# A change to a kernel

A Trainium2 kernel in Tile. Each change is traced through the code before it is run; then its result is given, and at the end why.

## The inputs

From the reference program:

~~~python
D_MODEL = 1024
BATCH = 1
SEQ = 512
DEPTH = 1
HEAD_DIM = 64
ATTN_HEADS = 8
DILATION_GROUPS = ((128, 1), (512, 4), (2048, 16))
N_GROUPS = len(DILATION_GROUPS)
ATTN_WIDTH = ATTN_HEADS * HEAD_DIM
QKV_WIDTH = N_GROUPS * ATTN_WIDTH
BLOCK = 128
ROPE_THETA = 10000.0
NEG_INF = -1e30
SSM_GROUP = 16
SSM_GROUPS = 32
SSM_WIDTH = SSM_GROUP * SSM_GROUPS
SSM_STATE = 64
DT_MIN = 1e-3
DT_MAX = 1e-1
N_BRANCH = 2
IN_WIDTH = 3 * QKV_WIDTH + SSM_WIDTH + N_BRANCH * D_MODEL
D_FF = -(-(8 * D_MODEL) // (3 * 256)) * 256
DN_ALPHA = (2.0 * DEPTH) ** 0.25
DN_BETA = (8.0 * DEPTH) ** -0.25
LN_EPS = 1e-5
kernel_name = "dilated_attn_s5_gated_hybrid_deepnorm"
~~~

The reference program's inputs, by name, type and shape:

~~~text
x: float32 [1, 512, 1024]
w_in: float32 [1, 1024, 7168]
b_gate: float32 [1, 2, 1024]
w_attn_br: float32 [1, 512, 1024]
w_ssm_br: float32 [1, 512, 1024]
w_out: float32 [1, 1024, 1024]
ssm_a_re: float32 [1, 32, 64]
ssm_a_im: float32 [1, 32, 64]
ssm_log_dt: float32 [1, 32]
ssm_b_re: float32 [1, 32, 64, 16]
ssm_b_im: float32 [1, 32, 64, 16]
ssm_c_re: float32 [1, 32, 16, 64]
ssm_c_im: float32 [1, 32, 16, 64]
ssm_d: float32 [1, 512]
w_glu: float32 [1, 512, 1024]
ln1_g: float32 [1, 1024]
ln1_b: float32 [1, 1024]
w_ff_gate: float32 [1, 1024, 2816]
w_ff_up: float32 [1, 1024, 2816]
w_ff_down: float32 [1, 2816, 1024]
ln2_g: float32 [1, 1024]
ln2_b: float32 [1, 1024]
~~~

## The kernel

This version passes the check below. Parts that the changes do not touch are left out, as marked.

~~~python
import math
from collections import deque
from contextlib import ExitStack
import numpy as np
import concourse.bass as bass
import concourse.tile as tile
from concourse import mybir
F32 = mybir.dt.float32
F32R = mybir.dt.float32r
I32 = mybir.dt.int32
AF = mybir.ActivationFunctionType
ALU = mybir.AluOpType
# ... lines 13 to 16 left out
NTT = S // P
DFF = 2816
NFF = DFF // P
# ... lines 20 to 39 left out
TOKENS = np.arange(S).reshape(128, 4).T.reshape(-1)
# ... lines 41 to 46 left out
        self.eng, self.ops = eng, deque()
# ... lines 48 to 67 left out
class Weights:
# ... lines 69 to 75 left out
        self.jobs, self.loads, self.after, self.extra = {}, {}, None, None
    def add(self, src, k, slot=None):
        self.units.append((src, k, slot))
# ... lines 79 to 100 left out
    def split(self):
# ... lines 102 to 107 left out
        self.flush()
# ... lines 109 to 121 left out
    def flush(self):
        if self.after:
            self.after()
            self.after = None
    def release(self):
        slot = self.held.popleft()
        if slot[0] is None and not self.extra_ok(slot[1]):
            return
        self.free.append(slot)
        self.split()
def emit(ctx, tc, i, out):
# ... lines 133 to 149 left out
    def split(hi, lo, src, scale=None):
        if scale is None:
            act.copy(hi, src)
            dve.tensor_tensor(lo, src, hi.bitcast(F32), op=ALU.subtract)
        else:
            act.mul(hi, src, scale)
            dve.scalar_tensor_tensor(lo, src, scale, hi.bitcast(F32), op0=ALU.mult, op1=ALU.subtract)
# ... lines 157 to 166 left out
    pa = ctx.enter_context(tc.tile_pool(name="pa", bufs=1))
# ... lines 168 to 188 left out
    for n in range(2, N_GLU, 2):
# ... lines 190 to 192 left out
        elif kind == "g":
# ... lines 194 to 259 left out
    def ts(o, a, s1, op0, s2=None, op1=None, eng=dve):
        if s2 is None:
            eng.tensor_scalar(o, a, s1, None, op0=op0)
        else:
            eng.tensor_scalar(o, a, s1, s2, op0=op0, op1=op1)
    def stt(o, a, s1, b, op0, op1, eng=dve):
        eng.scalar_tensor_tensor(o, a, s1, b, op0=op0, op1=op1)
    def tt(o, a, b, op, eng=dve):
        eng.tensor_tensor(o, a, b, op=op)
    def nearest(o, a, scale, eng):
        ts(o, a, scale, ALU.mult, eng=eng)
        ts(o, o, RND, ALU.add, eng=eng)
        ts(o, o, RND, ALU.subtract, eng=eng)
# ... lines 273 to 279 left out
        ts(w4, w1, 0.5, ALU.mult, eng=eng)
        stt(w2, w1, 2.12194440e-4, w2, ALU.mult, ALU.add, eng=eng)
        ts(w4, w4, RND, ALU.add, eng=eng)
        ts(w3, w2, 1.9875691500e-4, ALU.mult, eng=eng)
        ts(w4, w4, RND, ALU.subtract, eng=eng)
        stt(w3, w3, 1.3981999507e-3, w2, ALU.add, ALU.mult, eng=eng)
        tt(w5, w1, w4, ALU.subtract, eng=eng)
        stt(w3, w3, 8.3334519073e-3, w2, ALU.add, ALU.mult, eng=eng)
        ts(wi, w4, 127.0, ALU.add, 8388608.0, ALU.mult, eng=eng)
        stt(w3, w3, 4.1665795894e-2, w2, ALU.add, ALU.mult, eng=eng)
        ts(wj, w5, 127.0, ALU.add, 8388608.0, ALU.mult, eng=eng)
        stt(w3, w3, 1.6666665459e-1, w2, ALU.add, ALU.mult, eng=eng)
        stt(w3, w3, 5.0000001201e-1, w2, ALU.add, ALU.mult, eng=eng)
        tt(w3, w3, w2, ALU.mult, eng=eng)
        stt(w3, w3, 1.0, w2, ALU.add, ALU.add, eng=eng)
        tt(w3, w3, wi.bitcast(F32), ALU.mult, eng=eng)
        tt(o, w3, wj.bitcast(F32), ALU.mult, eng=eng)
# ... lines 297 to 304 left out
        tt(y2, y, y, ALU.mult, eng=r0)
# ... lines 306 to 311 left out
        tt(s, s, y, ALU.mult, eng=r0)
        stt(c, c, -0.5, y2, ALU.add, ALU.mult, eng=r0)
        tt(s, s, y, ALU.add, eng=r0)
        ts(c, c, 1.0, ALU.add, eng=r0)
# ... lines 316 to 328 left out
        tt(so, q0, s, ALU.mult, eng=late)
        tt(co, q0, c, ALU.mult, eng=late)
        tt(p0, q2, c, ALU.mult, eng=late)
        tt(p1, q2, s, ALU.mult, eng=late)
        tt(so, so, p0, ALU.add, eng=late)
        tt(co, co, p1, ALU.subtract, eng=late)
        tt(so, so, q1, ALU.mult, eng=late)
        tt(co, co, q1, ALU.mult, eng=late)
        return so, co
    def cmul(eng, dst_r, dst_i, ar, ai, br, bi, t0, t1):
        eng.tensor_tensor(dst_r, ar, br, op=ALU.mult)
        eng.tensor_tensor(t0, ai, bi, op=ALU.mult)
        eng.tensor_tensor(dst_i, ar, bi, op=ALU.mult)
        eng.tensor_tensor(t1, ai, br, op=ALU.mult)
        eng.tensor_tensor(dst_r, dst_r, t0, op=ALU.subtract)
        eng.tensor_tensor(dst_i, dst_i, t1, op=ALU.add)
# ... lines 345 to 363 left out
    tt(den, are, are, ALU.mult, eng=lb)
    tt(w0, aim, aim, ALU.mult, eng=lb)
# ... lines 366 to 368 left out
    tt(den, den, w0, ALU.add, eng=lb)
    lb.reciprocal(den, den)
    late.interleave(la, lb)
    tt(er, are, dtt, ALU.mult, eng=late)
    tt(dtt, aim, dtt, ALU.mult, eng=late)
    exp16(er, er, la)
    so, co = sincos16(dtt, [la])
    tt(ar1, er, co, ALU.mult, eng=late)
    tt(ai1, er, so, ALU.mult, eng=late)
    ts(w1, ar1, -1.0, ALU.add, eng=la)
    tt(w2, ai1, aim, ALU.mult, eng=la)
    tt(ci, ai1, are, ALU.mult, eng=la)
    tt(cr, w1, are, ALU.mult, eng=la)
    tt(w3, w1, aim, ALU.mult, eng=la)
    tt(cr, cr, w2, ALU.add, eng=la)
    tt(ci, ci, w3, ALU.subtract, eng=la)
    tt(cr, cr, den, ALU.mult, eng=la)
    tt(ci, ci, den, ALU.mult, eng=la)
# ... lines 387 to 396 left out
        ts(bgate, bgate, 0.5, ALU.mult, eng=eng)
# ... lines 398 to 538 left out
    def scan():
        s0, s1 = ssm["s", 0], ssm["s", 1]
        ca_, cb_ = (zt[:, 256 * j : 256 * (j + 1)].rearrange("p (g b) -> p g b", g=NGP) for j in range(2))
        mr, mi, mn = (bc(z, 16) for z in (a4[:, 0, :, 1], a4[:, 1, :, 1], neg[:, 0]))
        for s in range(1, 8):
            for cur, x0, m0, x1, m1 in ((s0, s0, mr, s1, mn), (s1, s1, mr, s0, mi)):
# ... lines 545 to 777 left out
    def merge_pair(hp):
# ... lines 779 to 785 left out
        if hp % 2 == 0:
            flush()
# ... lines 788 to 811 left out
    def split_y(q):
# ... lines 813 to 815 left out
        src = ssm["ych"].rearrange("p (q t) -> p q t", q=4)
        split(*(z[:, q, :] for z in gluin["y"]), src[:, q, :], 0.5)
# ... lines 818 to 864 left out
    def load_norm():
# ... lines 866 to 868 left out
        xn.append(home("g2", "lnb").rearrange("p (e d) -> p e d", e=2))
        sp.dma_start(xn[2], i["ln1"].unsqueeze(0).broadcast_to([P, 2, D]))
    def flush():
        while pending:
            pending.pop(0)()
# ... lines 874 to 905 left out
    def sum_x(n):
        h1, h2 = forms_x[0], forms_x[1]
        dst, src, add = ((h1[:, 0:4], h1[:, 0:4], xk(1, 0)), (h2[:, 0:4], h2[:, 0:4], xk(1, 1)),
                         (h2[:, 4:8], h1[:, 0:4], xk(1, 1)), (h1[:, 4:8], h2[:, 4:8], xk(0, 1)))[n]
        act.mul(dst, src, -1.0)
        pool.dma_start(dst, add, accum_op=ALU.add)
    def split_x(n):
# ... lines 913 to 919 left out
        src = (h1[:, 0:4], h2[:, 4:8], h2[:, 0:4], h1[:, 4:8])[n]
        two_steps(src, hi, lo)
    def two_steps(src, hi, lo):
        act.copy(hi, src)
        w.flush()
        w.after = lambda: tt(lo, src, hi.bitcast(F32), ALU.subtract)
# ... lines 926 to 938 left out
    def load_quad(j, b):
# ... lines 940 to 943 left out
        elif j < len(QUADS):
            c = slice(1024 * (b % 2), 1024 * (b % 2) + 1024)
            sp.dma_start(qr[r][:, c], i["w_quad"][j, r][:, c])
        elif b in (1, 3):
# ... lines 948 to 950 left out
    def prepare_quad(j, n):
        if n in (5, 6, 4):
            w.flush()
        a11, a12, a21, a22 = (qr[m // 2][:, 1024 * (m % 2) : 1024 * (m % 2) + 1024] for m in range(4))
# ... lines 955 to 959 left out
        if n == 5:
            tt(a21, a21, a22, ALU.add)
        elif n == 6:
            tt(a21, a21, a11, ALU.subtract)
            load_quad(j + 1, 0)
        elif n == 4:
            tt(a12, a12, a21, ALU.subtract)
            tt(a21, a22, a21, ALU.subtract)
        src = {1: a11, 5: a21, 6: a21, 2: a12, 7: a21, 3: a12, 4: a22}[n]
        act.copy(hi, src)
        w.flush()
        def rest():
            tt(lo, src, hi.bitcast(F32), ALU.subtract)
            if n in (7, 3, 4):
                load_quad(j + 1, {7: 2, 3: 1, 4: 3}[n])
        w.after = rest
# ... lines 976 to 983 left out
    def prepare_v():
        n, u = vleft.popleft()
        a11, a12, a21, a22 = (vraw[b][:, 1024 * u : 1024 * u + 1024] for b in range(4))
# ... lines 987 to 989 left out
        two_steps({1: a11, 2: a12, 5: a21, 6: a11, 3: a12, 7: a21, 4: a22}[n], hi, lo)
        if n == 5:
            tt(a11, a21, a11, ALU.subtract)
        elif n == 6:
            tt(a12, a12, a11, ALU.subtract)
        elif n == 3:
            tt(a21, a22, a11, ALU.subtract)
# ... lines 997 to 1009 left out
    def v_product(n, u):
        key = {1: "x", 6: "x", 7: "x", 4: "x", 2: "y", 5: "z", 3: "z"}[n]
        first = n in (1, 2, 5) and u == 0
        if first:
            vbank[key] = [bank(b, f"v{key}{b}") for b in {"x": (0, 7), "y": (1, 2), "z": (5, 6)}[key]]
        ws, xs = vops.pop((n, u)), forms_x["f"][n]
        for m, (p_, q_) in enumerate(((0, 0), (0, 1), (1, 0))):
            for e in range(2):
                for kk in range(2):
                    pe.matmul(vbank[key][e], xs[p_][:, 2 * u + kk, 128 * e : 128 * e + 128], ws[q_][:, kk, :],
                              start=(first and kk == m == 0), stop=(kk == 1 and m == 2), skip_group_check=True)
    def v_evict(n):
        for e in range(2):
# ... lines 1023 to 1026 left out
            elif n == 2:
                tt(dst(1, 0), dst(1, 0), y, ALU.add)
            elif n == 5:
                act.copy(dst(2, 1), z)
            elif n == 6:
                act.copy(dst(1, 1), x)
            elif n == 3:
                tt(dst(1, 1), dst(1, 1), z, ALU.add)
            elif n == 7:
# ... lines 1036 to 1045 left out
    def quad_bank(j, key):
        return bank({"x": 2 - 2 * (j % 2), "y": 2 * (j % 2), "z": 1}[key], f"q{key}{j}")
    def quad_product(j, n):
        key = {1: "x", 6: "x", 7: "x", 4: "x", 2: "y", 5: "z", 3: "z"}[n]
        first = n in (1, 2, 5)
        if first:
            qbank[key] = quad_bank(j, key)
        d = qbank[key]
# ... lines 1054 to 1060 left out
    def quad_out(j, f, h, src):
        g, un = QUADS[j]
        cs, src = slice(256 * h, 256 * h + 256), src.rearrange("p (e t) -> p e t", e=2)
        if g is None:
            if (f, h) == (0, 0):
                gate_home(3, 4, "gt")
            for e in range(2):
                ch = 12 + 2 * e + f
                act.activation(gts[3][:, 2 * e + f, cs], src[:, e, :], AF.Tanh, bias=bgate[:, ch : ch + 1], scale=0.5)
# ... lines 1070 to 1075 left out
        tt(dst[:, :, cs], src, c, ALU.mult)
        tt(z[:, :, cs], src, r, ALU.mult)
        if (f, h) in ((0, 1), (1, 0)):
            turn_half(dst, z)
    def quad_evict(j, n):
# ... lines 1081 to 1083 left out
        elif n == 1 and QUADS[j][0] is None:
# ... lines 1085 to 1090 left out
        elif n == 2:
            tt(s[1], s[1], y, ALU.add)
            quad_out(j, 0, 0, s[1])
        elif n == 7:
            tt(s[5], s[5], x, ALU.add)
            quad_out(j, 1, 1, s[5])
        elif n == 3:
# ... lines 1098 to 1112 left out
    for n in range(4, N_GLU):
# ... lines 1114 to 1118 left out
        elif kind == "v":
# ... lines 1120 to 1124 left out
        w.release()
        run_fill(n + 0.5)
    w.flush()
    for g in (1, 2):
        vs[g] = home((3, "g1", 0)[g], f"v{g}").rearrange("p (b c) -> p b c", b=4)
    for n, m in enumerate(VORDER):
        for u in range(2):
            now = VQ_AT + 8 * (n + u / 2) / 7
            if any(k <= now for k in fill):
                w.flush()
# ... lines 1135 to 1139 left out
            w.release()
    def extra(name, _):
        return home(X_HOMES[w.extra_quad], name, F32R)
    for j in range(len(QUADS)):
        for m, n in enumerate(QORDER):
            now = QUAD_AT + 4 * j + 4 * m / 7
            if any(k <= now for k in fill):
                w.flush()
# ... lines 1148 to 1158 left out
            w.release()
# ... lines 1160 to 1163 left out
    for n in range(4):
# ... lines 1165 to 1175 left out
        flush()
        split(gh_[:, n, :], gl_[:, n, :], th, 0.5)
        w.release()
        run_fill(OFF + N_GLU + n + 0.5)
    mx = act_pair("mix")
    for n in range(8):
        ws = w.views[N_BR + n]
        src = (gh_, gl_) if n < 4 else (merged["h"], merged["l"])
        bs = [brs(f"b{n}{c}") for c in range(2)]
        def part(c, ks):
            co = slice(128 * c, 128 * c + 128)
            for k in ks:
                mm3(bs[c], (ws[0][:, k, co], ws[1][:, k, co]), (src[0][:, k, :], src[1][:, k, :]), k == 0, k == 3)
        part(0, range(3))
        part(1, range(3))
        part(0, (3,))
        run_fill(OFF + N_BR + n)
        part(1, (3,))
        ts_ = [(2 * (n % 4) + c, *(gts[2 * j + n % 4 // 2][:, (2 * n + c) % 4, :] for j in range(2))) for c in range(2)]
        for c, (ch, t0, t1) in enumerate(ts_):
            if n < 4:
                stt(t1, t1, 1.0, bs[c], ALU.add, ALU.mult)
            else:
                stt(t0, t0, 1.0, bs[c], ALU.add, ALU.mult)
                tt(t0, t0, t1, ALU.add)
                act.mul(kslice(mx, ch)[0], t0, 0.5)
        flush()
        if n >= 4:
            for ch, t0, _ in ts_:
                hi, lo = kslice(mx, ch)
                stt(lo, t0, 0.5, hi.bitcast(F32), ALU.mult, ALU.subtract)
        w.release()
        run_fill(OFF + N_BR + n + 0.5)
    pa_ctx.close()
    pb = ctx.enter_context(tc.tile_pool(name="pb", bufs=1))
    bt = ctx.enter_context(tc.tile_pool(name="bt", bufs=2))
    w.free.extend((pb, n) for n in range(3, 5))
    lnb = xn[2]
    hns = [home(4 + j, f"hn{j}").rearrange("p (t d) -> p t d", t=2) for j in range(2)]
    hn = [hns[t // 2][:, t % 2, :] for t in range(NTT)]
    epsb = bt.tile([P, 1], F32, name="epsb", bufs=1)
    pool.memset(epsb, -0.5)
    def rstd(mv):
        ts(mv[:, 2:3], mv[:, 1:2], EPS, ALU.add)
        pool.tensor_tensor(mv[:, 3:4], mv[:, 2:3], epsb, op=ALU.pow)
    def norm_first(z, mv, ln, cs):
        stt(z[:, cs], z[:, cs], mv[:, 0:1], ln[:, 0, cs], ALU.subtract, ALU.mult)
    def norm_second(z, mv, ln, cs):
        stt(z[:, cs], z[:, cs], mv[:, 3:4], ln[:, 1, cs], ALU.mult, ALU.add)
    halves = [slice(512 * e, 512 * e + 512) for e in range(2)]
    def normalize(z, mv, ln):
        for cs in halves:
            norm_first(z, mv, ln, cs)
        for cs in halves:
            norm_second(z, mv, ln, cs)
    def normalize_shared(z, mv, ln, between=None):
        nm = bt.tile([P, 1], F32, tag="nm", name="nm")
        lo, hi = halves
        norm_first(z, mv, ln, lo)
        if between:
            between()
        stt(nm, mv[:, 0:1], -1.0, mv[:, 3:4], ALU.mult, ALU.mult)
        norm_second(z, mv, ln, lo)
        act.activation(z[:, hi], z[:, hi], AF.Identity, bias=nm, scale=mv[:, 3:4])
        pool.tensor_tensor(z[:, hi], z[:, hi], ln[:, 0, hi], op=ALU.mult)
        pool.tensor_tensor(z[:, hi], z[:, hi], ln[:, 1, hi], op=ALU.add)
    bst1 = [bt.tile([P, 2, 6], F32, name=f"bsta{t}", bufs=1) for t in range(NTT)]
    hp_ = tuple([home(h, f"h{n}{j}", F32R).rearrange("p (k t) -> p k t", k=4) for j, h in enumerate(hs)] for n, hs in (("h", (7, 8)), ("l", ("g1", 1))))
    ht = []
    NPR = NFF // 2
    ra, rb = {}, {}
    def load_a(j):
        z = wp.tile([P, 2048], F32, tag="wraw", name=f"ra{j}", bufs=2)
        if j < NPR:
            ra[j] = z
            sp.dma_start(z, i["w_gu"][2 * j])
        else:
            load_dn(z, 1, j - NPR)
    def load_b(j):
        z = home(("g0", 2)[j % 2], f"rb{j}")
        if j < NPR:
            rb[j] = z
            sp.dma_start(z, i["w_gu"][2 * j + 1])
        else:
            load_dn(z, 0, j - NPR)
    dn = {}
    def load_dn(z, block, q):
        dn[block, q] = z
# ... lines 1264 to 1285 stand in the diff
            tt(lo, src, hi.bitcast(F32), ALU.subtract)
            if n == 7:
                load_a(j + 2)
# ... lines 1289 to 1296 stand in the diff
        ws = w.views[N_OUT + n]
        for k in range(2):
            kk = 2 * (n % 4) + k
            mm3(d, kslice(mx, kk, slice(128 * t, 128 * t + 128)), (ws[0][:, k, :], ws[1][:, k, :]), kk == 0, kk == KT - 1)
    def wo_out(d, t, e):
        cs = slice(512 * e, 512 * e + 512)
        stt(hn[t][:, cs], xn[t // 2][:, t % 2, cs], ALPHA, d, ALU.mult, ALU.add)
        dve.bn_stats(bst1[t][:, e, :], hn[t][:, cs])
    hturn = ring(4, 5, 6, 7)
    def turn_h(t):
        z = hn[t]
        tsl = slice(128 * t, 128 * t + 128)
        if t % 2 == 0:
            ht.append(home((0, "g3")[t // 2], f"ht{t // 2}").rearrange("p (k t) -> p k t", k=KT))
        for j in range(2):
            b = hturn(f"hb{t}{j}")
            for e in range(4):
                k = 4 * j + e
                pe.transpose(b[:, 128 * e : 128 * e + 128], z[:, 128 * k : 128 * k + 128], ident)
            bv = b.rearrange("p (e c) -> p e c", e=4)
            full = ht[t // 2][:, 4 * j : 4 * j + 4, 128 * (t % 2) : 128 * (t % 2) + 128]
            act.copy(full, bv)
            act.copy(hp_[0][j][:, :, tsl], bv)
            tt(hp_[1][j][:, :, tsl], full, hp_[0][j][:, :, tsl].bitcast(F32), ALU.subtract)
    od = [bank(4 + t, f"wo0{t}") for t in range(NTT)]
    for n in range(4):
        for t in range(NTT):
            wo_mm(od[t], n, t)
        if n < 3:
            w.release()
            if n < 2:
                w.split()
    for t in range(NTT):
        wo_out(od[t], t, 0)
    od = [bank(t, f"wo1{t}") for t in range(NTT)]
# ... lines 1332 to 1343 stand in the diff
        if t < 2:
            normalize_shared(hn[t], mvs[t], lnb)
            w.split()
    normalize(hn[3], mvs[3], lnb)
    w.split()
    hdr = dr.tile([P, NTT, D], F32, name="hdr")
    FF_HOMES = ("act", "g2", 0, "g3", 4, 5)
    ffs = {}
    def ff_at(f, n):
        if f // 4 not in ffs:
            h = FF_HOMES[f // 4]
            z = ap_.tile([P, 2048], F32, tag="act", name=f"ff{f // 4}") if h == "act" else home(h, f"ff{f // 4}")
            ffs[f // 4] = z.rearrange("p (h f t) -> p h f t", h=2, f=4)
        return ffs[f // 4][:, :, f % 4 : f % 4 + n, :]
    sums = home(6, "sums").rearrange("p (n c) -> p n c", n=2)
    quad = home(3, "quad").rearrange("p (c e t) -> p c e t", c=4, e=2)
    for j in (0, 1):
        load_b(j)
    psb = {}
    def product(j, n):
# ... lines 1364 to 1369 stand in the diff
        wh, wl = ops.pop((j, n))
        mh, ml = forms[n]
        for m, (p_, q_) in enumerate(((wh, mh), (wh, ml), (wl, mh))):
            for e in range(2):
                for k in range(4):
                    c = d[:, 256 * e : 256 * e + 256]
                    pe.matmul(c, p_[:, e, k, :], q_[:, k, :], start=(b is not None and e == k == m == 0),
                              stop=(k == 3 and m == 2), skip_group_check=True)
    snaps = bt.tile([P, 3, 512], F32, tag="snaps", name="snaps", bufs=1)
    snap = {n: snaps[:, e] for e, n in enumerate("156")}
    def quarter(c):
        return quad[:, c].rearrange("p e t -> p (e t)")
    def finish_pair(j):
        tt(ff_at(2 * j, 2), *(z.rearrange("p (f h) t -> p h f t", f=2) for z in (snap["th"], quad[:, :, 1, :])), ALU.mult)
    def evict(j, n):
        if n == 1:
            act.copy(snap["1"], psb[j, "x"])
        elif n == 2:
            if j > 1:
                finish_pair(j - 1)
            tt(quarter(0), snap["1"], psb[j, "y"], ALU.add)
        elif n == 5:
            act.copy(snap["5"], psb[j, "z"])
        elif n == 6:
            act.copy(snap["6"], psb[j, "x"])
        elif n == 3:
            tt(quarter(1), snap["6"], psb[j, "z"], ALU.add)
        elif n == 7:
            tt(quarter(3), snap["5"], psb[j, "x"], ALU.add)
        else:
            act.copy(quarter(2), psb[j, "x"])
            snap["th"] = bt.tile([P, 1024], F32, tag="fth", name=f"fth{j}s", bufs=1).rearrange("p (c t) -> p c t", c=4)
            act.activation(snap["th"], quad[:, :, 0, :], AF.Silu)
    forms = {n: [hp_[m][n - 1][:, :, 0:256] for m in range(2)] for n in (1, 2)}
    def step(j, n):
# ... lines 1405 to 1418 stand in the diff
    t4 = ap_.tile([P, 2, 4, 256], F32R, tag="act", name="t4")
    t1 = [hp_[n][0][:, :, 256:512] for n in range(2)]
    forms.update({1: [hp_[n][0][:, :, 0:256] for n in range(2)], 2: [hp_[n][1][:, :, 0:256] for n in range(2)],
             3: [hp_[n][1][:, :, 256:512] for n in range(2)], 4: [t4[:, n] for n in range(2)], 5: t1,
             6: [t23[n][:, 4:8] for n in range(2)], 7: [t23[n][:, 0:4] for n in range(2)]})
# ... lines 1424 to 1442 stand in the diff
    dn_jobs = [(m, u) for m in (1, 2, 5, "b", 6, 3, 7, "a", 4) for u in range(3 if isinstance(m, str) else 4)]
    dn_prep = [(m, u) for m, u in dn_jobs]
    for e, m, nxt in (("b", 5, 6), ("a", 7, 4)):
        at_ = dn_prep.index((m, 2))
        dn_prep[at_ : at_ + 7] = [(e, 0), (m, 2), (e, 1), (m, 3), (e, 2), (nxt, 0), (nxt, 1)]
    dops, dslot, pieces = {}, {}, {}
    half = [slice(1024 * e, 1024 * e + 1024) for e in range(2)]
    def add_remainder(hi, lo, src):
        act.mul(lo, hi.bitcast(F32), -1.0)
        pool.dma_start(lo, src, accum_op=ALU.add)
    def plain_lo(e, p):
        add_remainder(*dops[e, p, "flat"], i["w_dp"]["ab".index(e), p])
    def two_steps(src, hi, lo):
        act.copy(hi, src)
        w.flush()
        w.after = lambda: tt(lo, src, hi.bitcast(F32), ALU.subtract)
    def prepare_dn(m, u):
        hi, lo = w.take_slot(f"d{m}{u}")
        dslot[m, u] = w.held.pop()
        dops[m, u] = tuple(z.rearrange("p (f c) -> p f c", f=2) for z in (hi, lo))
        if isinstance(m, str):
            dops[m, u, "flat"] = hi, lo
            pool.dma_start(hi, i["w_dp"]["ab".index(m), u])
            return
        b11, b21, b12, b22 = (dn[n, u // 2][:, half[u % 2]] if (n, u // 2) in dn else None for n in range(4))
        if m == 5:
            tt(b12, b12, b11, ALU.subtract)
        elif m == 6:
            tt(b11, b22, b12, ALU.subtract)
            if u % 2:
                sp.dma_start(dn[2, u // 2], i["w_dq"][0, u // 2])
        elif m == 7:
            tt(b12, b11, b12, ALU.subtract)
        elif m == 4:
            tt(b21, b21, b11, ALU.subtract)
        two_steps({1: b11, 2: b21, 3: b22, 4: b21, 5: b12, 6: b11, 7: b12}[m], hi, lo)
    dn_closures = [(lambda m=m, u=u: prepare_dn(m, u)) for m, u in dn_prep]
    w.jobs[ff_first].insert(len(w.jobs[ff_first]) - 1, dn_closures.pop(0))
    w.jobs[ff_first].extend(dn_closures)
    def ff_half(q, h):
        return ffs[q][:, h].rearrange("p f t -> p (f t)")
    def piece_sum(m, e):
        a11, a21, a12, a22 = (ff_half(q, h) for q in (e, e + 2) for h in range(2))
        if m == 5:
            tt(a21, a21, a22, ALU.add)
        elif m == 6:
            tt(a11, a21, a11, ALU.subtract)
        elif m == 3:
            tt(a12, a12, a11, ALU.subtract)
        elif m == 7:
            tt(a21, a22, a11, ALU.subtract)
    def piece(m, e, h):
        a11, a21, a12, a22 = (ff_half(q, hh) for q in (e, e + 2) for hh in range(2))
        src = {1: a11, 2: a12, 5: a21, 6: a11, 3: a12, 7: a21, 4: a22}[m]
        z = home(h, f"pc{m}{e}", F32R).rearrange("p (n c) -> p n c", n=2)
        hi, lo = z[:, 0], z[:, 1]
        pieces[m, e] = tuple(z.rearrange("p (f t) -> p f t", f=4) for z in (hi, lo))
        if m in (6, 3, 7):
            piece_sum(m, e)
        two_steps(src, hi, lo)
    plain_ff = {}
    def split_plain(q, h):
        hs = slice(0, 2) if q == 5 else slice(h, h + 1)
        fs = slice(0, 2 if q == 5 else 4)
        hi, lo = (z[:, hs] for z in plain_ff[q])
        two_steps(ffs[q][:, hs, fs], hi, lo)
    def place_plain(q):
        if q == 4:
            zs = [ap_.tile([P, 2048], F32R, tag="act", name=f"fp{n}") for n in "hl"]
        else:
            zs = [bt.tile([P, 1024], F32R, tag=t, name=f"fq{n}", bufs=1) for n, t in zip("hl", ("fth", "snaps"))]
        plain_ff[q] = [z.rearrange("p (h f t) -> p h f t", h=2, t=256) for z in zs]
    hns = [None, None]
    def load_h(n, h):
        hns[n] = home(h, f"hr{n}").rearrange("p (t d) -> p t d", t=2)
        sp.dma_start(hns[n], hdr[:, 2 * n : 2 * n + 2, :])
    def load_act(block, q):
        load_dn(ap_.tile([P, 2048], F32, tag="act", name=f"dn{block}{q}"), block, q)
    after_gu = {(2, 5): w.split, (8, 3): lambda: piece_sum(5, 0), (9, 3): lambda: piece_sum(5, 1), (10, 5): lambda: piece(1, 0, 7),
                (10, 6): lambda: piece(1, 1, "g1"), (10, 3): lambda: (load_h(0, 6), load_h(1, 1)),
                (10, 7): lambda: place_plain(4), (10, 4): lambda: (load_act(2, 0), piece(2, 0, 8))}
    acc = {}
    begun = set()
    keys = {1: "x", 6: "x", 7: "x", 4: "x", 2: "y", 5: "z", 3: "z"}
    def mm_dn(key, e, a, b, cs=slice(None)):
        if key not in acc:
            acc[key] = [bank({"x": 2, "y": 4, "z": 6, "w": 0, "v": 4}[key] + n, f"dn{key}{n}") for n in range(1 if key == "v" else 2)]
        for m, (p_, q_) in enumerate(((a[0], b[0]), (a[0], b[1]), (a[1], b[0]))):
            pe.matmul(acc[key][0 if key == "v" else e][:, cs], p_, q_[:, cs], start=(key, e) not in begun, stop=(m == 2),
                      skip_group_check=True)
            begun.add((key, e))
    def use(m, u, es=range(2), cs=slice(None)):
        ws = dops[m, u]
        for e in es:
            for f in range(2):
                a = [z[:, 2 * (u % 2) + f, 128 * e : 128 * e + 128] for z in pieces[m, u // 2]]
                mm_dn(keys[m], e, a, [z[:, f, :] for z in ws], cs)
    def release_dn(m, u):
        w.held.appendleft(dslot.pop((m, u)))
        w.release()
    for j, n in order[9:]:
        if (j, n) == (NPR - 1, 4):
            use(1, 0)
            release_dn(1, 0)
        product(j, n)
        evict(j, n)
        w.release()
        if (j, n) in after_gu:
            after_gu[j, n]()
    finish_pair(NPR - 1)
    load_dn(home(3, "dn21"), 2, 1)
    place_plain(5)
    hn = [hns[t // 2][:, t % 2, :] for t in range(NTT)]
    out_rows = out.rearrange("(c r) d -> r c d", r=NTT)
    def store(queues, t, z, cs):
        for h, q in enumerate(queues):
            q.dma_start(out_rows[t, 64 * h : 64 * h + 64, cs], z[64 * h : 64 * h + 64, cs])
    def use_plain(m, u):
        ws = dops[m, u]
        for t in (2, 3, 0, 1) if m == "b" else range(NTT):
            for f in range(2):
                a = [z[:, t // 2, (2 * u + f) % 4, 128 * (t % 2) : 128 * (t % 2) + 128] for z in plain_ff[4 + u // 2]]
                mm_dn(("yx" if m == "a" else "zw")[t // 2], t % 2, a, [z[:, f, :] for z in ws])
    bsts = [bt.tile([P, 3, 6], F32, name=f"bstb{t}", bufs=1) for t in range(NTT)]
    mvs = [bt.tile([P, 4], F32, name=f"mvb{t}", bufs=1) for t in range(NTT)]
    def take(key, n, d, alpha, stats=False):
        for e in range(2):
            z = hn[2 * n + e][:, halves[d]]
            if alpha:
                stt(z, z, ALPHA, acc[key][e], ALU.mult, ALU.add)
            else:
                tt(z, z, acc[key][e], ALU.add)
            if stats:
                dve.bn_stats(bsts[2 * n + e][:, d, :], z)
    def ready(t, n):
        dve.bn_aggr(mvs[t][:, 0:2], bsts[t][:, 0:n])
        rstd(mvs[t])
    def finish_tile(t):
        normalize_shared(hn[t], mvs[t], lnb2)
        for cs in halves:
            store((sp, sp), t, hn[t], cs)
    events = {(1, 1): lambda: piece(2, 1, 7), (1, 2): lambda: load_pair(3, 0),
              (1, 3): lambda: (take("x", 0, 0, True), piece(5, 0, "g1")),
              (2, 0): lambda: load_pair(3, 1), (2, 1): lambda: piece(5, 1, 8),
              (5, 0): lambda: split_plain(4, 0), (5, 1): lambda: split_plain(4, 1),
              (5, 3): lambda: (take("z", 1, 1, True), piece(6, 0, 7)),
              ("b", 0): lambda: (split_plain(5, 1), piece(6, 1, "g1")), ("b", 1): lambda: piece(3, 0, 8),
              ("b", 2): lambda: take("w", 1, 1, False),
              (6, 1): lambda: piece(3, 1, 7), (6, 2): lambda: load_pair(1, 0),
              (6, 3): lambda: (take("x", 0, 1, True), piece(7, 0, "g1")),
              (3, 0): lambda: load_pair(1, 1), (3, 1): lambda: piece(7, 1, 8),
              (7, 0): lambda: (load_norm2(), piece(4, 0, 7)), (7, 2): lambda: piece(4, 1, "g1"),
              (7, 3): lambda: take("x", 1, 1, False, True), ("a", 1): lambda: take("z", 0, 1, False, True)}
    plain_at = {(2, 3): ("b", 0), (5, 1): ("b", 1), (3, 3): ("a", 0), (7, 1): ("a", 1)}
    plain_first = {(5, 3): ("b", 2), (7, 3): ("a", 2)}
    def load_pair(block, q):
        load_dn(wp.tile([P, 2048], F32, tag="wraw", name=f"dn{block}{q}", bufs=2), block, q)
    def load_norm2():
        late_["lnb2"] = home(3, "lnb2").rearrange("p (e d) -> p e d", e=2)
        sp.dma_start(late_["lnb2"], i["ln2"].unsqueeze(0).broadcast_to([P, 2, D]))
    late_ = {}
    for m, u in dn_jobs[1:-4]:
        (use_plain if isinstance(m, str) else use)(m, u)
        if (m, u) in plain_first:
            plain_lo(*plain_first[m, u])
        if (m, u) in events:
            events[m, u]()
        release_dn(m, u)
        if (m, u) in plain_at:
            plain_lo(*plain_at[m, u])
    w.flush()
    lnb2 = late_["lnb2"]
    take("y", 0, 0, False, True)
    cs = slice(256, 512)
    stt(hn[3][:, cs], hn[3][:, cs], ALPHA, acc["x"][1][:, cs], ALU.mult, ALU.add)
    for t in range(2):
        ready(t, 2)
    for u in range(4):
        use(4, u, (0,))
        if u % 2 == 0:
            finish_tile(u // 2)
    for u in range(4):
        use(4, u, (1,), slice(0, 256))
    z = hn[2][:, halves[0]]
# ... lines 1627 to 1629 left out
    norm_first(hn[2], mvs[2], lnb2, halves[0])
    z = hn[3][:, 0:256]
# ... lines 1632 to 1635 left out
    stt(nm, mvs[2][:, 0:1], -1.0, mvs[2][:, 3:4], ALU.mult, ALU.mult)
    norm_second(hn[2], mvs[2], lnb2, halves[0])
    norm_first(hn[2], mvs[2], lnb2, ends[0])
    norm_second(hn[2], mvs[2], lnb2, ends[0])
    z = hn[2][:, ends[1]]
    act.activation(z, z, AF.Identity, bias=nm, scale=mvs[2][:, 3:4])
    pool.tensor_tensor(z, z, lnb2[:, 0, ends[1]], op=ALU.mult)
    pool.tensor_tensor(z, z, lnb2[:, 1, ends[1]], op=ALU.add)
    for e in halves:
        store((sp, sp), 2, hn[2], e)
# ... lines 1646 to 1648 left out
    z = hn[3][:, cs]
    tt(z, z, acc["v"][0][:, cs], ALU.add)
    dve.bn_stats(bsts[3][:, 2, :], z)
    end, mv = hn[3], mvs[3]
# ... lines 1653 to 1658 left out
def constants():
# ... lines 1660 to 1669 left out
    order = np.arange(P)
    q, j = order[:, None], order[None, :]
    near = np.concatenate([j >= q, j <= q], 1)
    order = TOKENS[:P] // 4
    q, j = order[:, None], order[None, :]
# ... lines 1675 to 1678 left out
def layout(a):
# ... lines 1680 to 1700 left out
    def quad(pa, pb):
        t = np.stack([pa, pb]).reshape(2, P, 2, 2, 4, P)
        return t.transpose(2, 1, 3, 0, 4, 5).reshape(2, P, 2048)
    w_quad = np.stack([quad(parts[10][6], parts[10][7]) if g is None else quad(parts[1 + 3 * g][un], parts[2 + 3 * g][un]) for g, un in QUADS])
# ... lines 1705 to 1747 left out
~~~

## The check

Each version is built for the chip and then run in the instruction-level simulator with its race detector on. The run must end, and the outputs must be finite and agree with the reference within bounds. A version can fail by a data race, a semaphore race, a deadlock, NaN or inf, wrong values, a read of memory that it has not written, or a refusal by the build. The simulator fills memory that was never written with NaN and refuses most reads of bytes that still belong to an earlier tile. Tile gives a tile its slot at its first write; tiles of one tag take their slots in the order in which the code first writes them, while other ready work may be reordered; a deadlock over slots is found when the kernel is built.

## Change 1, to the kernel above

~~~diff
--- before.py
+++ after.py
@@ -1264,22 +1264,28 @@
         sp.dma_start(z, i["w_dq"][block, q])
     w.loads[ff_first] = deque((lambda j=j: load_a(j)) for j in (0, 1))
     ops = {}
+    def quad_sum(j, n, s4, eng):
+        a11, a12 = (ra[j][:, 1024 * e : 1024 * e + 1024] for e in range(2))
+        a21, a22 = (rb[j][:, 1024 * e : 1024 * e + 1024] for e in range(2))
+        s0, s1 = sums[:, 0], sums[:, 1]
+        if n == 5:
+            tt(s0, a21, a22, ALU.add, eng=eng)
+        elif n == 6:
+            tt(s1, s0, a11, ALU.subtract, eng=eng)
+        elif n == 3:
+            tt(s4, a12, s1, ALU.subtract, eng=eng)
+        else:
+            tt(s1, a11, a21, ALU.subtract, eng=eng)
     def prepare(j, n):
         hi, lo = w.take_slot(f"{j}{n}")
         ops[j, n] = tuple(z.rearrange("p (e k c) -> p e k c", e=2, k=4) for z in (hi, lo))
         a11, a12 = (ra[j][:, 1024 * e : 1024 * e + 1024] for e in range(2))
         a21, a22 = (rb[j][:, 1024 * e : 1024 * e + 1024] if j in rb else None for e in range(2))
         s0, s1 = (sums[:, e] if n in (5, 6, 3, 7) else None for e in range(2))
-        src = {1: a11, 2: a12, 4: a22, 5: s0, 6: s1, 3: s0, 7: s1}[n]
-        eng = dve if j else pool
-        if n == 5:
-            tt(s0, a21, a22, ALU.add, eng=eng)
-        elif n == 6:
-            tt(s1, s0, a11, ALU.subtract, eng=eng)
-        elif n == 3:
-            tt(s0, a12, s1, ALU.subtract, eng=eng)
-        elif n == 7:
-            tt(s1, a11, a21, ALU.subtract, eng=eng)
+        s4 = late_sum if (j, n) == (0, 3) else s0
+        src = {1: a11, 2: a12, 4: a22, 5: s0, 6: s1, 3: s4, 7: s1}[n]
+        if n in (5, 6, 3, 7) and (j or n == 7):
+            quad_sum(j, n, s4, dve if j else pool)
         act.copy(hi, src)
         w.flush()
         def rest():
@@ -1289,8 +1295,8 @@
             elif n == 4:
                 load_b(j + 2)
         w.after = rest
-    order = [(0, 1), (0, 2), (1, 1), (1, 2)]
-    for j in range(NPR):
+    order = [(0, 1), (0, 2), (1, 1), (1, 2), (0, 3), (0, 5), (0, 6), (0, 7), (0, 4)]
+    for j in range(1, NPR):
         order += [(j, 2)] * (j > 1) + [(j, 5), (j, 6), (j, 3), (j, 7)] + [(j + 1, 1)] * (0 < j < NPR - 1) + [(j, 4)]
     w.jobs[ff_first] = deque((lambda j=j, n=n: prepare(j, n)) for j, n in order)
     def wo_mm(d, n, t):
@@ -1332,12 +1338,12 @@
     w.release()
     mvs = [bt.tile([P, 4], F32, name=f"mva{t}", bufs=1) for t in range(NTT)]
     for t in range(NTT):
+        if t == 3:
+            normalize_shared(hn[2], mvs[2], lnb)
         for n in range(4, 8):
             wo_mm(od[t], n, t)
             if n == (None, None, 6, 5)[t]:
                 turn_h(t - 2)
-        if t == 3:
-            normalize_shared(hn[2], mvs[2], lnb)
         wo_out(od[t], t, 1)
         dve.bn_aggr(mvs[t][:, 0:2], bst1[t])
         rstd(mvs[t])
@@ -1364,6 +1370,8 @@
         x, y, z = ((0, 1, 4), (2, 3, 5))[j % 2]
         b = {1: x, 2: y, 5: z}.get(n)
         key = {1: "x", 6: "x", 7: "x", 4: "x", 2: "y", 5: "z", 3: "z"}[n]
+        if (j, n) == (0, 3):
+            b, key = 5, "w"
         if b is not None:
             psb[j, key] = bank(b, f"fs{j}{key}")
         d = psb[j, key]
@@ -1405,14 +1413,17 @@
         product(j, n)
         evict(j, n)
         w.release()
-    step(0, 1)
+    late_sum = quad[:, 2:4].rearrange("p c e t -> p (c e t)")
+    for n in (5, 6, 3):
+        quad_sum(0, n, late_sum, pool)
+    product(0, 1)
+    evict(0, 1)
     product(0, 2)
     evict(0, 2)
     for t in (2, 3):
         turn_h(t)
     for t in range(NTT):
         sp.dma_start(hdr[:, t, :], hn[t])
-    w.release()
     h1, h2 = ht
     s2 = bt.tile([P, 1024], F32, tag="fth", name="s2", bufs=1).rearrange("p (k t) -> p k t", k=4)
     t23 = [ap_.tile([P, KT, 256], F32R, tag="act", name=f"t23{n}") for n in "hl"]
@@ -1424,19 +1435,30 @@
     tt(h1[:, 0:4], h2[:, 0:4], h1[:, 0:4], ALU.subtract)
     tt(s2, h2[:, 4:8], h1[:, 0:4], ALU.subtract)
     tt(h2[:, 0:4], h2[:, 4:8], h2[:, 0:4], ALU.subtract, eng=pool)
+    w.release()
+    w.flush()
     split(t1[0], t1[1], h1[:, 0:4])
     product(1, 1)
     w.release()
     tt(h1[:, 4:8], h1[:, 4:8], s2, ALU.subtract, eng=pool)
+    w.flush()
     split(*forms[6], s2)
     product(1, 2)
-    step(0, 5)
+    w.release()
+    product(0, 3)
+    w.release()
     split(*forms[7], h2[:, 0:4])
-    step(0, 6)
+    product(0, 5)
+    evict(0, 5)
+    w.release()
     split(*forms[4], h1[:, 4:8])
-    for n in (3, 7, 4):
+    product(0, 6)
+    evict(0, 6)
+    evict(0, 3)
+    tt(quarter(1), quarter(1), psb[0, "w"], ALU.add)
+    w.release()
+    for n in (7, 4):
         step(0, n)
-    w.release()
     evict(1, 1)
     finish_pair(0)
     evict(1, 2)
~~~

### Trace

1. Hunks in order.
 a. `quad_sum` is factored out of `prepare`. Destinations are `sums[:, 0]`, `sums[:, 1]` and, for n=3, `s4`. For j=0 `prepare` now forms only the n=7 sum itself, and (0,3) reads `late_sum`.
 b. `order` for j=0 becomes (0,1),(0,2),(1,1),(1,2),(0,3),(0,5),(0,6),(0,7),(0,4).
 c. `normalize_shared(hn[2], ...)` moves ahead of the t=3 `wo_mm` loop.
 d. `product(0,3)` opens its own bank 5 under key "w".
 e. `late_sum` is quarters 2 and 3 of `quad`. Three Pool sums are issued ahead of `product(0,1)`, and two releases leave this place.
 f. Releases, two `w.flush()` calls and products are reordered; `evict(0,3)` gains an add of `psb[0, "w"]`; a trailing release goes.

2. Hunk a, operands. With `a11, a12` from `ra[0]` and `a21, a22` from `rb[0]`, the early calls give s0 = a21+a22, s1 = s0−a11 and late_sum = a12−s1. These are the old formulas. `load_b(0)` is traced before them in `for j in (0, 1): load_b(j)`, and `load_a(0)` filled `ra`. All operands are SBUF, which Pool may use; the PSUM page bars Pool only from PSUM. `late_sum` flattens [2, 2, 256] to 1024 columns, the size of `a12`. No fault here.

3. Is `late_sum` bound before `prepare(0, 3)` runs? That job is the fifth. Before `sums` exists no job beyond the fourth could have run in the old code either, since `sums[:, e]` is evaluated for n=5. So (0,3) is prepared at or after the first new `w.release()`, which follows the assignment. Closed.

4. Can quarters 2 and 3 be overwritten while `late_sum` is needed? Quarter 3 is written in `evict(0,7)` and quarter 2 in `evict(0,4)`, both through `step` at the end. The remainder of (0,3) is traced earlier: with four jobs prepared at the start, (0,3) is prepared at release 1 and the next line is `w.flush()`. `evict(0,2)` touches `quarter(0)` only. Closed.

5. Hunk c. At t=3 `mvs[2]` already holds `rstd` from trip t=2, and `lnb` is `xn[2]`. Hence `hn[2]` is normalized after `wo_out(od[2], 2, 1)`, and `turn_h(2)` comes much later. Tile orders the accesses.

6. Hunk d, banks. For j=0, x=0, y=1, z=4; "w" takes 5. Bank 5 is also z of j=1, first used by `product(1,5)`, which is traced after the add that reads `psb[0, "w"]`. `b is not None` gives `start` on the first matmul of (0,3), so its bits are cleared in a bank of its own. `psb[0, "z"]` now holds product 5 alone, copied to `snap["5"]`. Quarter 1 becomes snap6 + z + w, equal to the old snap6 + (5 + 3). The final add has only one PSUM input, as the PSUM page requires of VectorE. The sums agree.

7. Releases. Old: (step 1), one after `hdr`, one after `product(1,1)`, steps 5, 6, 3, 7, 4, one at the end: nine. New: after the `h2` subtraction, after (1,1), (1,2), (0,3), (0,5), (0,6), steps 7 and 4: eight. One slot stays in `held` longer.

8. Does the missing release leave a unit unprepared? Take four jobs prepared at the start, from the release before `mvs` and the three `w.split()` calls. (0,3) is ready after release 1 and used after release 3; (0,5) after release 2, used after 4; (0,6) after 3, used after 5. The tail loop then runs with one fewer ahead. With the extra split at (2,5), four stay in flight. The strictest later need is `plain_first[5, 3]`, which wants b0, b1, (5,3) and b2 together, also four. The depth rests on `split` and `take_slot`, partly left out, so this is a narrow margin, not a finding.

9. Now the deferred remainders. In `prepare`, the order inside one job is: `quad_sum` (when it applies), `act.copy(hi, src)`, `w.flush()`, then `w.after = rest`. So a job's `lo = src - hi` is traced only at the following flush, normally in the next job after that job's own sum has been written. Does the new order keep every source intact until then?

10. Old order for j=0: 5 (s0), 6 (s1), 3 (s0), 7 (s1). Job 3 overwrites s0 while 6's remainder is pending on s1. Job 7 overwrites s1 while 3's is pending on s0; 6's had been flushed inside job 3. Safe, by alternation.

11. New order: 3 (late_sum), 5 (s0), 6 (s1), 7 (s1). Jobs 6 and 7 are now neighbours with the same buffer. Job (0,6) runs `act.copy(hi, s1)` and leaves `tt(lo, s1, hi...)` in `w.after`. Job (0,7) then starts with `quad_sum(0, 7, ...)`: `tt(s1, a11, a21, ALU.subtract, eng=eng)`. Only after that and its own `act.copy` comes `w.flush()`, which emits the remainder of 6.

12. Does one of the added flushes fall between them? By step 8, release 1 prepares 3, then a flush; release 2 prepares 5, then `tt(h1[:, 4:8], ...)` and a flush; release 3 prepares 6; then `product(0, 3)`; release 4 prepares 7. Nothing flushes between releases 3 and 4. With fewer jobs prepared at the start, 6 and 7 fall on later consecutive releases, between which also stand only products, evictions and the local `split`, not `w.flush()`.

13. Might `Weights.split` or `take_slot` flush on entry? A `self.flush()` is printed near line 108 with its method partly left out. `prepare_quad` opens with `if n in (5, 6, 4): w.flush()` exactly where it changes a source in place, which would be needless if entry flushed. The printed code points to no entry flush.

14. Consequence. Tile orders accesses by trace order, so there is no race: the copy reads old s1, Pool then writes a11−a21, and the DVE subtraction reads the new s1. lo of (0,6) becomes (a11−a21) − hi6, so hi+lo represents a11−a21, not a21+a22−a11. Bytes are initialized and finite. Product 6 for pair 0 is wrong by the order of the weights themselves, and it enters x, `snap["6"]`, and from these quarters 1, 2 and 3.

15. Remaining places. `load_a(2)` in the remainder of (0,7) and `load_b(2)` in that of (0,4) come after the last reads of `ra[0]` and `rb[0]`. `s2` is read by `split(*forms[6], s2)` before "fth" is reused in `evict(0,4)`. For j≥1 the order is still 5, 6, 3, 7.

16. Weighing. The overwritten s1 is met on every schedule and gives finite wrong numbers in feed-forward pair 0. The slot depth of step 8 is only a possible refusal. Forecast: the run ends and its values disagree with the reference.

Verdict before the run: it gives wrong values (chance of passing: 7 in 100).

### Result

The version read memory that it had not written, or went out of bounds.

~~~text
RuntimeError: Attempt to read data for sbuf tensor wlo0_d53_7357 (id: 632) accessed memory that's potentially conflicting with
  - wlo0_d51_7285 (line 96, 
~~~

## Trying a fix

Step 8 found the lost depth but passed it as narrow. d53 is (5,3) and d51 is (5,1), both in wlo0. With four in flight, b0, b1, (5,3), b2, job (6,0) has not flushed d53's remainder: `use(5, 3)` reads d51's bytes. The message is cut. Step 11's fault is mended too.

~~~diff
--- before.py
+++ after.py
@@ -1286,4 +1286,6 @@
         src = {1: a11, 2: a12, 4: a22, 5: s0, 6: s1, 3: s4, 7: s1}[n]
         if n in (5, 6, 3, 7) and (j or n == 7):
+            if not j:
+                w.flush()
             quad_sum(j, n, s4, dve if j else pool)
         act.copy(hi, src)
@@ -1460,4 +1462,5 @@
     for n in (7, 4):
         step(0, n)
+    w.release()
     evict(1, 1)
     finish_pair(0)
~~~

The ninth release frees (0,4), already used, and prepares (1,7), as before the change. From `order[9:]` on the depth is the old one, so (6,0) writes d53's remainder before `use(5, 3)`. The flush in (0,7) reads s1 before Pool replaces it and only moves a subtraction earlier. The early sums and bank 5 remain as changed; a wrong value that the read error hid is the main risk, and a small one. Chance of passing: 90 in 100.

The patched version passed the check.

The pass agrees with one lost slot; the patched version was not run on a chip. The added release cures this and gives up the change's removal of the trailing one. The flush in (0,7) should cure step 11's overwrite, but no run tested it alone; with four jobs prepared at the start, a flush just after `product(0, 3)` should also serve (not run). In the forecast, "(6,0) writes d53's remainder" is false: with five slots `split_plain(4, 1)` flushes it earlier.

## Why change 1 failed

The rule is in the code: a numbered unit's `lo` is written only when something flushes `w.after`. `release_dn` returns only its own slot, so the leftover slot never comes back. Before the change, the release after `use(5, 0)` prepared (5,3), and the event `split_plain(4, 1)` flushed it. The counts of four and five slots rest on `split` and `take_slot`, which are partly left out; that d53 lies where d51 lay agrees with four in the failing version. A chip would be harmed: the matmul is traced before the write, so it would multiply a stale remainder (not run).

The trace in hindsight. Step 7 counted eight releases against nine correctly. Step 8 then closed it with "which wants b0, b1, (5,3) and b2 together, also four". It assumed that a prepared slot is a written slot, and checked only that the tiles exist. The printed `prepare_dn` returns early for a string `m`, before the flush. Counting `dn_prep` (index 13 for (5,3), 14 for ("b", 2), 15 for (6,0), from 0) against four slots puts the preparation of (5,3) after the event `split_plain(4, 1)`, and no flush stands between that preparation and `use(5, 3)`. Step 16 wrongly ranked this as "only a possible refusal", and its forecast that the run ends was false.

The s1 overwrite of steps 11 to 14 follows from the printed order, but no run showed it by itself. The message supports step 13: a flush on every slot taken would have written the missing `lo` when ("b", 2) was prepared.

To carry over. When a change alters the number or the order of release calls, check for every slot with a deferred `lo` which later call flushes it before the first use, and do not count jobs that return without flushing.
